# Reuse of loaded stationary operands in the three-product matmuls, with TensorE issued in program order

A Trainium2 kernel in Tile, reviewed for correctness before it was run.

## The reference

~~~python
import math
import jax, jax.numpy as jnp
from jax import lax
import numpy as np
D_MODEL = 1024
BATCH = 1
SEQ = 512
DEPTH = 2
HEAD_DIM = 64
H_A = 8
KV_RANK = 128
H_IDX = 8
D_IDX = 64
TOPK_MAX = 256
H_B = 8
Q_BLOCK = 128
N_BUCKETS = 32
T5_MAX_DIST = 128
G_C = 8
CHUNK = 128
C_WIDTH = G_C * HEAD_DIM
G_D = 8
D_WIDTH = G_D * HEAD_DIM
CONV_W = 3
D_FF = 2816
N_EVEN = (DEPTH + 1) // 2
N_ODD = DEPTH // 2
ALPHA = (2.0 * DEPTH) ** 0.25
BETA = (8.0 * DEPTH) ** -0.25
LN_EPS = 1e-5
EVEN_WIDTHS = (H_A * HEAD_DIM, KV_RANK, H_IDX * D_IDX, D_IDX, H_IDX,
               H_B * HEAD_DIM, H_B * HEAD_DIM, H_B * HEAD_DIM, H_B)
ODD_WIDTHS = (C_WIDTH, C_WIDTH, D_WIDTH, D_WIDTH, D_WIDTH)
EVEN_PROJ = sum(EVEN_WIDTHS)
ODD_PROJ = sum(ODD_WIDTHS)
EVEN_MIX = H_A * HEAD_DIM + H_B * HEAD_DIM
ODD_MIX = C_WIDTH + D_WIDTH
kernel_name = "hybrid_dsa_fox_gmlp_shortconv_trunk"
def _split(h, widths):
    out, off = [], 0
    for w in widths:
        out.append(h[..., off:off + w])
        off += w
    return out
def layer_norm(x, g, b=None):
    xf = x.astype(jnp.float32)
    mu = jnp.mean(xf, axis=-1, keepdims=True)
    xc = xf - mu
    var = jnp.mean(xc * xc, axis=-1, keepdims=True)
    y = xc * lax.rsqrt(var + LN_EPS) * g.astype(jnp.float32)
    if b is not None:
        y = y + b.astype(jnp.float32)
    return y.astype(x.dtype)
def causal_dwconv(z, w):
    width, ch = w.shape
    return lax.conv_general_dilated(
        z, w[:, None, :].astype(z.dtype), window_strides=(1,),
        padding=[(width - 1, 0)], dimension_numbers=('NWC', 'WIO', 'NWC'),
        feature_group_count=ch)
def t5_bucket(dist):
    max_exact = N_BUCKETS // 2
    n = jnp.maximum(dist, 0)
    nf = jnp.maximum(n, 1).astype(jnp.float32)
    large = max_exact + (jnp.log(nf / max_exact) / math.log(T5_MAX_DIST / max_exact)
                         * (N_BUCKETS - max_exact)).astype(jnp.int32)
    large = jnp.minimum(large, N_BUCKETS - 1)
    return jnp.where(n < max_exact, n, large)
def to_blocks(a):
    return jnp.moveaxis(a.reshape(a.shape[0], -1, Q_BLOCK, *a.shape[2:]), 1, 0)
def from_blocks(a):
    a = jnp.moveaxis(a, 0, 1)
    return a.reshape(a.shape[0], -1, *a.shape[3:])
def even_mixer(x, w_in, w_uk, w_uv, b_f, w_o, rel_bias):
    bsz, seq, _ = x.shape
    k_sel = min(TOPK_MAX, seq // 4)
    n_blk = seq // Q_BLOCK
    h = x @ w_in
    q_a, c_kv, q_idx, k_idx, w_idx, q_b, k_b, v_b, f_in = _split(h, EVEN_WIDTHS)
    q_a = q_a.reshape(bsz, seq, H_A, HEAD_DIM)
    q_lat = jnp.einsum('bshd,hrd->bshr', q_a, w_uk) * (HEAD_DIM ** -0.5)
    q_idx = q_idx.reshape(bsz, seq, H_IDX, D_IDX) * (D_IDX ** -0.5)
    w_idx = w_idx * (H_IDX ** -0.5)
    q_b = q_b.reshape(bsz, seq, H_B, HEAD_DIM) * (HEAD_DIM ** -0.5)
    k_b = k_b.reshape(bsz, seq, H_B, HEAD_DIM)
    v_b = v_b.reshape(bsz, seq, H_B, HEAD_DIM)
    log_f = jax.nn.log_sigmoid(f_in.astype(jnp.float32) + b_f.astype(jnp.float32))
    cum_f = jnp.cumsum(log_f, axis=1)
    cum_f_keys = jnp.swapaxes(cum_f, 1, 2)
    key_pos = jnp.arange(seq)
    bidx = jnp.arange(bsz)[:, None, None]
    def block(args):
        i, ql, qi, wi, qb, fq = args
        q_pos = i * Q_BLOCK + jnp.arange(Q_BLOCK)
        causal = key_pos[None, :] <= q_pos[:, None]
        idx = jnp.einsum('bthd,bsd->bths', qi, k_idx)
        score = jnp.einsum('bth,bths->bts', wi, jax.nn.relu(idx)).astype(jnp.float32)
        score = jnp.where(causal[None], score, -jnp.inf)
        _, sel = lax.top_k(score, k_sel)
        valid = sel <= q_pos[None, :, None]
        c_sel = c_kv[bidx, sel]
        la = jnp.einsum('bthr,btkr->bhtk', ql, c_sel).astype(jnp.float32)
        bias = rel_bias[t5_bucket(q_pos[None, :, None] - sel)]
        la = la + jnp.moveaxis(bias, -1, 1).astype(jnp.float32)
        la = jnp.where(valid[:, None], la, -jnp.inf)
        pa = jax.nn.softmax(la, axis=-1).astype(c_sel.dtype)
        oa = jnp.einsum('bhtk,btkr->bthr', pa, c_sel)
        lb = jnp.einsum('bthd,bshd->bhts', qb, k_b).astype(jnp.float32)
        lb = lb + jnp.swapaxes(fq, 1, 2)[..., None] - cum_f_keys[:, :, None, :]
        lb = jnp.where(causal[None, None], lb, -jnp.inf)
        pb = jax.nn.softmax(lb, axis=-1).astype(v_b.dtype)
        ob = jnp.einsum('bhts,bshd->bthd', pb, v_b)
        return oa, ob
    oa, ob = lax.map(block, (jnp.arange(n_blk), to_blocks(q_lat), to_blocks(q_idx),
                             to_blocks(w_idx), to_blocks(q_b), to_blocks(cum_f)))
    o_a = jnp.einsum('bshr,hrd->bshd', from_blocks(oa), w_uv).reshape(bsz, seq, H_A * HEAD_DIM)
    o_b = from_blocks(ob).reshape(bsz, seq, H_B * HEAD_DIM)
    return jnp.concatenate([o_a, o_b], axis=-1) @ w_o
def odd_mixer(x, w_in, sgu_g, sgu_w, sgu_b, conv_w, w_o):
    bsz, seq, _ = x.shape
    h = x @ w_in
    u, v, g_b, g_c, z = _split(h, ODD_WIDTHS)
    u = jax.nn.gelu(u)
    v = layer_norm(jax.nn.gelu(v).reshape(bsz, seq, G_C, HEAD_DIM), sgu_g)
    v = v.reshape(bsz, seq // CHUNK, CHUNK, G_C, HEAD_DIM)
    mix = jnp.einsum('gts,bnsgd->bntgd', jnp.tril(sgu_w), v) + jnp.swapaxes(sgu_b, 0, 1)[:, :, None]
    o_c = u * mix.reshape(bsz, seq, C_WIDTH)
    o_d = g_b * causal_dwconv(g_c * z, conv_w)
    return jnp.concatenate([o_c, o_d], axis=-1) @ w_o
def conv_ffn(x, w_up, conv_w, w_down):
    h = causal_dwconv(x @ w_up, conv_w)
    g, v = jnp.split(h, 2, axis=-1)
    return (jax.nn.silu(g) * v) @ w_down
def setup_inputs(seed: int = 0) -> dict:
    key = jax.random.key(seed)
    ks = jax.random.split(key, 18)
    def nrm(k, shape, scale):
        return jax.random.normal(k, shape, jnp.float32) * scale
    return {
        "x": nrm(ks[0], (BATCH, SEQ, D_MODEL), 1.0),
        "ln_g": 1.0 + nrm(ks[1], (DEPTH, 2, D_MODEL), 0.02),
        "ln_b": nrm(ks[2], (DEPTH, 2, D_MODEL), 0.02),
        "rel_bias": nrm(ks[3], (N_BUCKETS, H_A), 0.5),
        "ev_w_in": nrm(ks[4], (N_EVEN, D_MODEL, EVEN_PROJ), D_MODEL ** -0.5),
        "ev_w_uk": nrm(ks[5], (N_EVEN, H_A, KV_RANK, HEAD_DIM), KV_RANK ** -0.5),
        "ev_w_uv": nrm(ks[6], (N_EVEN, H_A, KV_RANK, HEAD_DIM), KV_RANK ** -0.5),
        "ev_b_f": jax.random.uniform(ks[7], (N_EVEN, H_B), jnp.float32, 1.0, 4.0),
        "ev_w_o": nrm(ks[8], (N_EVEN, EVEN_MIX, D_MODEL), BETA * EVEN_MIX ** -0.5),
        "od_w_in": nrm(ks[9], (N_ODD, D_MODEL, ODD_PROJ), D_MODEL ** -0.5),
        "od_sgu_g": 1.0 + nrm(ks[10], (N_ODD, G_C, HEAD_DIM), 0.02),
        "od_sgu_w": nrm(ks[11], (N_ODD, G_C, CHUNK, CHUNK), CHUNK ** -0.5),
        "od_sgu_b": 1.0 + nrm(ks[12], (N_ODD, G_C, CHUNK), 0.1),
        "od_conv_w": nrm(ks[13], (N_ODD, CONV_W, D_WIDTH), CONV_W ** -0.5),
        "od_w_o": nrm(ks[14], (N_ODD, ODD_MIX, D_MODEL), BETA * ODD_MIX ** -0.5),
        "ffn_w_up": nrm(ks[15], (DEPTH, D_MODEL, 2 * D_FF), D_MODEL ** -0.5),
        "ffn_conv_w": nrm(ks[16], (DEPTH, CONV_W, 2 * D_FF), CONV_W ** -0.5),
        "ffn_w_down": nrm(ks[17], (DEPTH, D_FF, D_MODEL), BETA * D_FF ** -0.5),
    }
def reference(x, ln_g, ln_b, rel_bias, ev_w_in, ev_w_uk, ev_w_uv, ev_b_f, ev_w_o,
              od_w_in, od_sgu_g, od_sgu_w, od_sgu_b, od_conv_w, od_w_o,
              ffn_w_up, ffn_conv_w, ffn_w_down):
    for layer in range(DEPTH):
        j = layer // 2
        if layer % 2 == 0:
            m = even_mixer(x, ev_w_in[j], ev_w_uk[j], ev_w_uv[j], ev_b_f[j], ev_w_o[j], rel_bias)
        else:
            m = odd_mixer(x, od_w_in[j], od_sgu_g[j], od_sgu_w[j], od_sgu_b[j], od_conv_w[j], od_w_o[j])
        x = layer_norm(ALPHA * x + m, ln_g[layer, 0], ln_b[layer, 0])
        f = conv_ffn(x, ffn_w_up[layer], ffn_conv_w[layer], ffn_w_down[layer])
        x = layer_norm(ALPHA * x + f, ln_g[layer, 1], ln_b[layer, 1])
    return x
_drawn_inputs = setup_inputs
def setup_inputs(seed=0):
    import zlib
    import numpy as np
    out = dict(_drawn_inputs(seed))
    spreads = {}
    factors = {'rel_bias': 3.304, 'od_sgu_g': 8.0, 'od_sgu_b': 3.646}
    for name, (base, spread) in spreads.items():
        noise = np.random.default_rng([zlib.crc32(name.encode()), seed]).standard_normal(out[name].shape)
        drawn = base * np.exp(spread * noise) if base else spread * noise
        out[name] = __import__('jax').numpy.asarray(drawn.astype(out[name].dtype))
    for name, factor in factors.items():
        out[name] = (out[name] * factor).astype(out[name].dtype)
    return out
~~~

## The kernel before

This version passed the check below.

~~~python
import math
from contextlib import ExitStack
import numpy as np
import concourse.bass as bass
import concourse.tile as tile
from concourse import mybir
F32 = mybir.dt.float32
FR = mybir.dt.float32r
AF = mybir.ActivationFunctionType
ALU = mybir.AluOpType
PSUM = bass.MemoryType.PSUM
AFTER = mybir.DependencyInfo(mybir.DependencyClass.NoSync, mybir.DependencyReason.DATA)
S = 512
D = 1024
NCH = 4
HD = 64
NH = 8
TOPK = 128
FF = 2816
NFF = FF // 128
ALPHA = float(4.0 ** 0.25)
EPS = 1e-5
BIG = 1e30
TAIL = 4
NORM = ("AAPP", "AADD")
SEQ = ("LBT3S3VN", "LBT2S3VN")
S1, S2, S3, S4 = 4, 3, 1, 2
def _f(ap):
    return ap.bitcast(F32)
dve = [None]
class Stream:
    def __init__(self, nc, src, raw, parts, ahead):
        self.nc, self.src, self.raw, self.parts = nc, src, raw, parts
        self.n = src.shape[0]
        self.ahead = ahead
        self.got = {}
        self.pending = {}
        self.loaded = 0
        self.split_to = 0
        self.hooks = {}
        self.big = {}
    def load_to(self, n):
        while self.loaded < min(n, self.n):
            t = self.raw.tile([128, 1024], F32, name="raw")
            self.nc.sync.dma_start(t, self.src[self.loaded])
            self.pending[self.loaded] = t
            self.loaded += 1
    def _split(self, i):
        nc = self.nc
        self.load_to(i + 1)
        t = self.pending.pop(i)
        if i in self.hooks:
            self.hooks.pop(i)(t)
        if i in self.big:
            q = self.big.pop(i)()
            hi, lo = (q[:, 2 * j:2 * j + 2].rearrange("p a b -> p (a b)") for j in range(2))
        else:
            hi = self.parts.tile([128, 1024], FR, name="whi")
            lo = self.parts.tile([128, 1024], FR, name="wlo")
        nc.scalar.copy(hi, t)
        dve[0] = nc.vector.tensor_tensor(out=lo, in0=t, in1=_f(hi), op=ALU.subtract)
        self.got[i] = (hi, lo)
    def ready(self, n):
        while self.split_to < min(n, self.n):
            self._split(self.split_to)
            self.split_to += 1
    def get(self, i):
        while self.split_to < min(i + 1 + self.ahead, self.n):
            self._split(self.split_to)
            self.split_to += 1
        return self.got.pop(i)
def _body(ctx, tc, A):
    nc = tc.nc
    E = ctx.enter_context
    cst = E(tc.tile_pool(name="cst", bufs=1))
    quads = E(tc.tile_pool(name="quads", bufs=13))
    rawp = E(tc.tile_pool(name="rawp", bufs=3))
    wp = E(tc.tile_pool(name="wp", bufs=3))
    tmp = E(tc.tile_pool(name="tmp", bufs=8))
    sm = E(tc.tile_pool(name="sm", bufs=4))
    ps = E(tc.tile_pool(name="ps", bufs=8, space=PSUM))
    dr = E(tc.tile_pool(name="dr", bufs=1, space=bass.MemoryType.DRAM))
    def bank():
        return ps.tile([128, 512], F32, name="bank")
    def temp():
        return tmp.tile([128, 512], F32, name="temp")
    def quad(dt=FR):
        return quads.tile([128, 4, 512], dt, name="quad")
    ws = Stream(nc, A["ws"], rawp, wp, 2)
    base = [0]
    def unit():
        i = base[0]
        base[0] += 1
        return ws.get(i)
    xq = [[quad(), quad()], [quad(), quad()]]
    ws.load_to(1)
    def load_x(c):
        for j in range(2):
            r = temp()
            k = 2 * c + j
            nc.sync.dma_start(r, A["xT"][:, k])
            hi, lo = xq[0][k // 4][:, k % 4], xq[1][k // 4][:, k % 4]
            nc.scalar.copy(hi, r)
            nc.vector.tensor_tensor(out=lo, in0=r, in1=_f(hi), op=ALU.subtract)
    for c in range(4):
        load_x(c)
    ident = cst.tile([128, 128], F32)
    nc.gpsimd.memset(ident, 1.0)
    nc.gpsimd.affine_select(out=ident, in_=ident, pattern=[[-1, 128]], compare_op=ALU.is_equal,
                            fill=0.0, base=0, channel_multiplier=1)
    mhalf = cst.tile([128, 1], F32)
    nc.vector.memset(mhalf, -0.5)
    mhalf8 = cst.tile([128, 8], F32)
    nc.vector.memset(mhalf8, -0.5)
    bf = cst.tile([128, 1], F32)
    nc.gpsimd.dma_start(bf[64:72], A["b_f"])
    def mm3(out, a, b, first, last):
        nc.tensor.matmul(out, a[0], b[0], start=first, stop=False)
        nc.tensor.matmul(out, a[0], b[1], start=False, stop=False)
        return nc.tensor.matmul(out, a[1], b[0], start=False, stop=last)
    def xk(xt, k, a=0, b=S):
        return xt[0][k // 4][:, k % 4, a:b], xt[1][k // 4][:, k % 4, a:b]
    def wk(w, a, b):
        return w[0][:, a:b], w[1][:, a:b]
    def half(w, xt, p, a, b):
        for k in range(8):
            m = mm3(p[:, a:b], wk(w, k * 128, k * 128 + 128), xk(xt, k, a, b), k == 0, k == 7)
        return m
    def proj(w, xt):
        p = bank()
        half(w, xt, p, 0, S)
        return p
    def proj_steps(w, xt, p):
        for k in range(8):
            mm3(p, wk(w, k * 128, k * 128 + 128), xk(xt, k), k == 0, k == 7)
            yield
    last_mm = [None]
    def proj_t(us, xt, n):
        p = bank()
        for k in range(8):
            o = (k % 2) * 512
            last_mm[0] = mm3(p, xk(xt, k, n * 128, n * 128 + 128), wk(us[k // 2], o, o + 512), k == 0, k == 7)
        return p
    def cut2(hi, lo, p, scale=1.0):
        if scale == 1.0:
            nc.scalar.copy(hi, p)
            dve[0] = nc.vector.tensor_tensor(out=lo, in0=p, in1=_f(hi), op=ALU.subtract)
        else:
            nc.scalar.mul(hi, p, scale)
            dve[0] = nc.vector.scalar_tensor_tensor(out=lo, in0=p, scalar=scale, in1=_f(hi),
                                           op0=ALU.mult, op1=ALU.subtract)
    def load_gb(l, i):
        q = quad(F32)
        for s, src in enumerate((A["ln_g"], A["ln_b"])):
            nc.gpsimd.dma_start(q[:, 2 * s:2 * s + 2].rearrange("p a b -> p (a b)"),
                                src[l, i].partition_broadcast(128))
        return [q[:, j] for j in range(4)]
    def load_res(src, n):
        r = []
        for hf in range(2):
            t = temp()
            nc.gpsimd.dma_start(t, src[n * 128:n * 128 + 128, hf * 512:hf * 512 + 512])
            r.append(t)
        return r
    def ln_chunk(n, ph, res, gb, dst):
        st = sm.tile([128, 2, 6], F32, name="st")
        mv = sm.tile([128, 2], F32, name="mv")
        ve = sm.tile([128, 1], F32, name="ve")
        rs = sm.tile([128, 1], F32, name="rs")
        for hf in range(2):
            nc.vector.scalar_tensor_tensor(out=res[hf], in0=res[hf], scalar=ALPHA, in1=ph[hf],
                                           op0=ALU.mult, op1=ALU.add)
            nc.vector.bn_stats(st[:, hf], res[hf])
        nc.vector.bn_aggr(mv, st)
        nc.vector.tensor_scalar(ve, mv[:, 1:2], EPS, None, op0=ALU.add)
        nc.gpsimd.tensor_tensor(out=rs, in0=ve, in1=mhalf, op=ALU.pow)
        for hf in range(2):
            r = res[hf]
            nc.vector.scalar_tensor_tensor(out=r, in0=r, scalar=mv[:, 0:1], in1=gb[hf],
                                           op0=ALU.subtract, op1=ALU.mult)
            if n < NCH - 1:
                nc.scalar.mul(r, r, rs)
                nc.gpsimd.tensor_tensor(out=r, in0=r, in1=gb[2 + hf], op=ALU.add)
            else:
                nc.vector.scalar_tensor_tensor(out=r, in0=r, scalar=rs, in1=gb[2 + hf],
                                               op0=ALU.mult, op1=ALU.add)
            nc.sync.dma_start(dst[n * 128:n * 128 + 128, hf * 512:hf * 512 + 512], r)
    def ln_turn(n, res, xt, after):
        for hf in range(2):
            r = res[hf]
            p = bank()
            for j in range(4):
                t = nc.tensor.transpose(p[:, j * 128:j * 128 + 128], r[:, j * 128:j * 128 + 128], ident)
                if j == 0 and after is not None:
                    tc.add_manual_dep(t.ins, after.ins.name, AFTER, reason="behind the products that hide the norm")
            c = slice(n * 128, n * 128 + 128)
            cut2(xt[0][hf][:, :, c], xt[1][hf][:, :, c], p.rearrange("p (a b) -> p a b", a=4))
    def out_ln(lhs, nk, res_src, l, i, dst, nbig, last=False):
        pb = [[None, None] for _ in range(NCH)]
        for hf in range(2):
            for n in range(NCH):
                pb[n][hf] = bank()
        head = nk - TAIL
        for k in range(head, nk + (0 if last else nbig)):
            ws.big[base[0] + k] = quad
        for k in range(head):
            w = unit()
            for hf in range(2):
                for n in range(NCH):
                    mm3(pb[n][hf], lhs(k, n), wk(w, hf * 512, hf * 512 + 512), k == 0, False)
        us = [unit() for _ in range(TAIL)]
        gb = load_gb(l, i)
        xt = None if last else [[quad(), quad()], [quad(), quad()]]
        rs = []
        for n in range(NCH):
            rs.append(load_res(res_src, n))
            for hf in range(2):
                for k in range(head, nk):
                    m = mm3(pb[n][hf], lhs(k, n), wk(us[k - head], hf * 512, hf * 512 + 512),
                            k == 0, k == nk - 1)
                if not last and hf == 0 and n >= 2:
                    ln_turn(n - 2, rs[n - 2], xt, m)
            ln_chunk(n, pb[n], rs[n], gb, dst)
            if not last:
                ws.ready(base[0] + n + 1)
        late = None if last else [lambda m, n=n: ln_turn(n, rs[n], xt, m) for n in (2, 3)]
        return xt, late
    def ffn(l, xt, late, res_src, dst, last):
        cw = fcw[l]
        with tc.tile_pool(name=f"ffx{l}", bufs=2) as fx:
            hq = []
            def conv(p, j):
                t = temp()
                nc.scalar.mul(t, p, cw[:, j, 2:3])
                nc.vector.scalar_tensor_tensor(out=t[:, 1:], in0=p[:, :S - 1], scalar=cw[:, j, 1:2], in1=t[:, 1:],
                                               op0=ALU.mult, op1=ALU.add)
                nc.vector.scalar_tensor_tensor(out=t[:, 2:], in0=p[:, :S - 2], scalar=cw[:, j, 0:1], in1=t[:, 2:],
                                               op0=ALU.mult, op1=ALU.add)
                return t
            for i in range(NFF):
                if i % 2 == 0:
                    hq.append(quad() if len(hq) < 9 else fx.tile([128, 4, 512], FR, name="quadx"))
                q = hq[-1]
                if i < 2:
                    if i == 0:
                        first = []
                        for j in range(4):
                            w = unit()
                            p = bank()
                            m = half(w, xt, p, 0, 256)
                            first.append((w, p))
                            if j % 2 == 1:
                                late[j // 2](m)
                        for w, p in first:
                            half(w, xt, p, 256, 512)
                    pg, pv = first[2 * i][1], first[2 * i + 1][1]
                else:
                    pg = proj(unit(), xt)
                    pv = proj(unit(), xt)
                tg = conv(pg, i)
                nc.scalar.activation(tg, tg, AF.Silu)
                tv = conv(pv, NFF + i)
                nc.vector.tensor_tensor(out=tv, in0=tg, in1=tv, op=ALU.mult)
                hi, lo = q[:, i % 2], q[:, 2 + i % 2]
                nc.scalar.copy(hi, tv)
                nc.vector.tensor_tensor(out=lo, in0=tv, in1=_f(hi), op=ALU.subtract)
            def lhs(k, n):
                c = slice(n * 128, n * 128 + 128)
                return hq[k // 2][:, k % 2, c], hq[k // 2][:, 2 + k % 2, c]
            return out_ln(lhs, NFF, res_src, l, 1, dst, 4, last)
    x1 = dr.tile([S, D], F32, name="x1")
    x2 = dr.tile([S, D], F32, name="x2")
    x3 = dr.tile([S, D], F32, name="x3")
    with ExitStack() as m0:
        M = m0.enter_context
        mc = M(tc.tile_pool(name="mc", bufs=1))
        dp = M(tc.tile_pool(name="dp", bufs=3))
        ptp = M(tc.tile_pool(name="ptp", bufs=2))
        OFF = [0, 128, 384, 768]
        misc = quad()
        w = unit()
        p = proj(w, xq)
        cw = temp()
        nc.scalar.copy(cw, p)
        nc.scalar.copy(misc[0:64, 0], p[0:64])
        nc.vector.tensor_tensor(out=misc[0:64, 1], in0=p[0:64], in1=_f(misc[0:64, 0]), op=ALU.subtract)
        nc.scalar.copy(misc[64:128, 0], _f(misc[0:64, 0]))
        nc.vector.tensor_copy(misc[64:128, 1], _f(misc[0:64, 1]))
        z = temp()
        e = temp()
        g = slice(64, 72)
        nc.scalar.activation(z[g], cw[g], AF.Identity, bias=bf[g])
        nc.vector.scalar_tensor_tensor(out=e[g], in0=z[g], scalar=-1.0, in1=z[g], op0=ALU.mult, op1=ALU.max)
        nc.scalar.activation(e[g], e[g], AF.Exp, scale=-1.0)
        nc.scalar.activation(e[g], e[g], AF.Ln, bias=1.0)
        nc.vector.scalar_tensor_tensor(out=z[g], in0=z[g], scalar=0.0, in1=e[g], op0=ALU.min, op1=ALU.subtract)
        nc.vector.memset(e[g], 1.0)
        nc.vector.tensor_tensor_scan(out=cw[g], data0=e[g], data1=z[g], initial=0.0, op0=ALU.mult, op1=ALU.add)
        fk_d = dr.tile([NH, S], F32, name="fk_d")
        nc.gpsimd.dma_start(fk_d, cw[g])
        for k in range(5, 9):
            ws.big[base[0] + k] = quad
        qi = [quad(), quad()]
        for m in range(4):
            p = proj(unit(), xq)
            for s, (a, b) in enumerate(((slice(0, 64), slice(64, 128)), (slice(64, 128), slice(0, 64)))):
                nc.scalar.mul(qi[s][a, m], p[a], float(HD ** -0.5))
                nc.vector.scalar_tensor_tensor(out=qi[s][b, m], in0=p[a], scalar=float(HD ** -0.5),
                                               in1=_f(qi[s][a, m]), op0=ALU.mult, op1=ALU.subtract)
        p = bank()
        for n in range(NCH):
            nc.tensor.transpose(p[:, n * 128:n * 128 + 128], cw[:, n * 128:n * 128 + 128], ident)
        p3 = p.rearrange("p (a b) -> p a b", a=4)
        nfq = mc.tile([128, NCH, NH], F32)
        nc.scalar.mul(nfq, p3[:, :, 64:72], -1.0)
        wi = mc.tile([128, NCH, NH], F32)
        nc.scalar.mul(wi, p3[:, :, 96:104], float(NH ** -0.5))
        p = proj(unit(), xq)
        cut2(misc[:, 2], misc[:, 3], p)
        c_hi, c_lo = misc[:, 2], misc[:, 3]
        oh = temp()
        nc.gpsimd.dma_start(oh[:32], A["onehot"])
        rb = mc.tile([32, NH], F32)
        nc.gpsimd.dma_start(rb, A["rel_bias"])
        p = bank()
        nc.tensor.matmul(p[:NH, :384], rb, oh[:32, :384], start=True, stop=True)
        t = temp()
        nc.scalar.mul(t[:NH, :384], p[:NH, :384], -1.0)
        tb_d = dr.tile([NH, 384], F32, name="tb_d")
        nc.gpsimd.dma_start(tb_d, t[:NH, :384])
        p = bank()
        nc.tensor.matmul(p[:, :NH], oh[:32, 384:512], rb, start=True, stop=True)
        far = mc.tile([128, NH], F32)
        nc.scalar.mul(far, p[:, :NH], -1.0)
        tp_d = dr.tile([NH, 128, 384], F32, name="tp_d")
        nc.gpsimd.dma_start(tp_d, tb_d[:, None, :].to_broadcast([NH, 128, 384]))
        T5 = mc.tile([128, NH, 256], F32)
        nc.gpsimd.dma_start(T5, bass.AP(tensor=tp_d.tensor, offset=tp_d.offset + 127,
                                      ap=[[383, 128], [128 * 384, NH], [1, 256]]))
        nc.gpsimd.affine_select(out=T5[:, :, 128:], in_=T5[:, :, 128:], pattern=[[0, NH], [-1, 128]],
                                compare_op=ALU.is_ge, fill=BIG, base=0, channel_multiplier=1)
        sel = [None] + [mc.tile([128, 128 * (j + 1)], F32, name=f"sel{j}") for j in (1, 2, 3)]
        def scores(j):
            n = 128 * (j + 1)
            for h in range(NH):
                c = slice(j * 128, j * 128 + 128)
                p = bank()
                for s in range(2):
                    nc.tensor.matmul(p[:, :n], qi[h % 2][:, h // 2, c], misc[:, s, :n], start=s == 0, stop=s == 1)
                t = temp()
                nc.scalar.activation(t[:, :n], p[:, :n], AF.Relu)
                s = wi[:, j, h:h + 1]
                if h == 0:
                    nc.vector.tensor_scalar(sel[j], t[:, :n], s, None, op0=ALU.mult)
                else:
                    nc.vector.scalar_tensor_tensor(out=sel[j], in0=t[:, :n], scalar=s, in1=sel[j],
                                                   op0=ALU.mult, op1=ALU.add)
            nc.gpsimd.affine_select(out=sel[j][:, n - 128:], in_=sel[j][:, n - 128:], pattern=[[-1, 128]],
                                    compare_op=ALU.is_ge, fill=-3e38, base=0, channel_multiplier=1)
        def choose():
            for j in (1, 2, 3):
                n = 128 * (j + 1)
                wk2 = temp()
                src = sel[j]
                for r in range(TOPK // 8):
                    m8 = sm.tile([128, 8], F32, name="m8")
                    m = nc.vector.max(out=m8, in_=src)
                    tc.add_manual_dep(m.ins, dve[0].ins.name, AFTER, reason="rounds keep pace with the products")
                    nc.vector.match_replace(out=wk2[:, :n], in_to_replace=m8, in_values=src, imm_value=-3.4e38)
                    src = wk2[:, :n]
                    yield
                nc.vector.tensor_tensor(out=sel[j], in0=wk2[:, :n], in1=sel[j], op=ALU.is_equal)
                nc.gpsimd.tensor_scalar(sel[j], sel[j], BIG, 0.0, op0=ALU.mult, op1=ALU.add)
        for j in (1, 2, 3):
            scores(j)
        bg = choose()
        def step(n=1):
            for _ in range(n):
                next(bg, None)
        us = [unit() for _ in range(4)]
        vB = [quad(), quad()]
        for n in range(NCH):
            p = proj_t(us, xq, n)
            cut2(vB[0][:, n], vB[1][:, n], p)
            step(S1)
        made = {}
        finished = set()
        def pair_b(i):
            q = made[i] = quad()
            if i >= 1:
                ws.big[base[0] + 3] = quad
            for s, scale in ((0, -float(HD ** -0.5)), (2, 1.0)):
                w = unit()
                p = bank()
                for _ in proj_steps(w, xq, p):
                    yield
                cut2(q[:, s], q[:, s + 1], p, scale)
                if i < 2:
                    step(S2)
            finished.add(i)
        ukv = []
        vA = []
        def pair_a(i):
            if i == 0:
                step(100)
            if i == 0:
                ukv.append(unit())
                vA.extend([quad(), quad()])
                for n in range(NCH):
                    p = bank()
                    c = slice(n * 128, n * 128 + 128)
                    mm3(p, (c_hi[:, c], c_lo[:, c]), wk(ukv[0], 512, 1024), True, True)
                    cut2(vA[0][:, n], vA[1][:, n], p)
                    yield
            q = made[4 + i] = quad()
            p = bank()
            mm3(p, wk(ukv[0], i * 128, i * 128 + 128), (c_hi, c_lo), True, True)
            cut2(q[:, 2], q[:, 3], p)
            yield
            w = unit()
            p = bank()
            yield from proj_steps(w, xq, p)
            cut2(q[:, 0], q[:, 1], p, -float(HD ** -0.5))
            finished.add(4 + i)
        fks = []
        def load_fk(h):
            if h < NH:
                fks.append(temp())
                nc.sync.dma_start(fks[-1], fk_d[h].partition_broadcast(128))
        load_fk(0)
        load_fk(1)
        def bias_b(h):
            d = dp.tile([128, 1280], F32, name="d")
            fk = fks.pop(0)
            for j in range(NCH):
                n = 128 * (j + 1)
                o = OFF[j]
                nc.gpsimd.tensor_scalar(d[:, o:o + n], fk[:, :n], 1.0, nfq[:, j, h:h + 1],
                                        op0=ALU.mult, op1=ALU.add)
                nc.gpsimd.affine_select(out=d[:, o + n - 128:o + n], in_=d[:, o + n - 128:o + n],
                                        pattern=[[-1, 128]], compare_op=ALU.is_ge, fill=BIG, base=0,
                                        channel_multiplier=1)
            load_fk(h + 2)
            return d
        def bias_a(h):
            d = dp.tile([128, 1280], F32, name="d")
            nc.gpsimd.tensor_copy(d[:, :128], T5[:, h, 128:])
            for j in (1, 2, 3):
                n = 128 * (j + 1)
                o = OFF[j]
                nc.gpsimd.tensor_tensor(out=d[:, o + n - 256:o + n], in0=sel[j][:, n - 256:], in1=T5[:, h],
                                        op=ALU.add)
                if j > 1:
                    nc.gpsimd.tensor_scalar(d[:, o:o + n - 256], sel[j][:, :n - 256], 1.0, far[:, h:h + 1],
                                            op0=ALU.mult, op1=ALU.add)
            return d
        oq = []
        def dslice(d, j):
            return d[:, OFF[j]:OFF[j] + 128 * (j + 1)]
        st_ = {}
        biases = {}
        def bias(h):
            if h < 16:
                biases[h] = (bias_b if h < 8 else bias_a)(h % 8)
        def logits(h):
            q = made[h // 2]
            d = biases.pop(h)
            r = slice(64 * (h % 2), 64 * (h % 2) + 64)
            b01, b2, b3 = bank(), bank(), bank()
            lg = [b01[:, :128], b01[:, 128:384], b2[:, :384], b3]
            for j in range(NCH):
                n = 128 * (j + 1)
                c = slice(j * 128, j * 128 + 128)
                mm3(lg[j], (q[r, 0, c], q[r, 1, c]), (q[r, 2, :n], q[r, 3, :n]), True, True)
            st_[h] = (d, lg)
        def soft(h):
            d, lg = st_[h]
            mn = sm.tile([128, 4], F32, name="mn")
            den = sm.tile([128, 4], F32, name="den")
            rd = sm.tile([128, 4], F32, name="rd")
            for j in range(NCH):
                dj = dslice(d, j)
                dve[0] = nc.vector.tensor_tensor_reduce(out=dj, in0=lg[j], in1=dj, scale=1.0, scalar=3e38,
                                               op0=ALU.add, op1=ALU.min, accum_out=mn[:, j:j + 1])
                nc.scalar.activation(dj, dj, AF.Exp, bias=mn[:, j:j + 1], scale=-1.0, accum_out=den[:, j:j + 1])
            st_[h] = (d, den, rd)
        def soft2(h):
            d, den, rd = st_[h]
            for js in ((0, 1, 2), (3,)):
                c = slice(js[0], js[-1] + 1)
                nc.vector.reciprocal(rd[:, c], den[:, c])
                for j in js:
                    dj = dslice(d, j)
                    e = NORM[h // 8][j]
                    if e == "A":
                        nc.scalar.mul(dj, dj, rd[:, j:j + 1])
                    elif e == "P":
                        nc.gpsimd.tensor_scalar(dj, dj, rd[:, j:j + 1], 0.0, op0=ALU.mult, op1=ALU.add)
                    else:
                        nc.vector.tensor_scalar(dj, dj, rd[:, j:j + 1], None, op0=ALU.mult)
        def turn(h):
            d = st_[h][0]
            pts = []
            for group in ((0,), (1,), (2, 3)):
                p = bank()
                o0 = 0
                for i in group:
                    for j in range(i, NCH):
                        nc.tensor.transpose(p[:, o0:o0 + 128], d[:, OFF[j] + i * 128:OFF[j] + i * 128 + 128], ident)
                        o0 += 128
                pt = ptp.tile([128, 2, o0], FR, name=f"pt{group[0]}")
                cut2(pt[:, 0], pt[:, 1], p[:, :o0])
                o0 = 0
                for i in group:
                    n = 512 - 128 * i
                    pts.append((i, pt[:, 0, o0:o0 + n], pt[:, 1, o0:o0 + n]))
                    o0 += n
            st_[h] = {i: (a, b) for i, a, b in pts}
        oq = []
        def values(h):
            pts = st_.pop(h)
            if h % 4 == 0:
                oq.append(quad())
            i = h // 2
            o = (oq[-1][:, i % 2], oq[-1][:, 2 + i % 2])
            v = vB if h < 8 else vA
            b0 = 64 * (h % 2)
            r = slice(b0, b0 + 64)
            p = bank()
            m = b0 + 64
            hv = h % 8
            for i in range(NCH):
                f = slice(64 * hv - b0, 64 * hv + 64)
                mm3(p[:m, i * 128:], (v[0][:, i, f], v[1][:, i, f]), pts[i], i == 0, i == NCH - 1)
            cut2(o[0][r], o[1][r], p[r])
        def work():
            for i in range(2, 4):
                yield from pair_b(i)
            for i in range(4):
                yield from pair_a(i)
        for i in range(2):
            for _ in pair_b(i):
                pass
        todo = work()
        def fill(n):
            for _ in range(n):
                next(todo, None)
        bias(0)
        for h in range(17):
            for c in SEQ[h // 8 if h < 16 else 1]:
                if c == "L" and h < 16:
                    while h // 2 not in finished and next(todo, "end") != "end":
                        pass
                    logits(h)
                elif c == "B":
                    bias(h + 1)
                elif c == "S" and h < 16:
                    soft(h)
                    step(S3)
                elif c == "N" and h < 16:
                    soft2(h)
                    step(S4)
                elif c == "T" and h >= 1:
                    turn(h - 1)
                elif c == "V" and h >= 1:
                    values(h - 1)
                elif c.isdigit():
                    fill(int(c))
        def lhs(k, n):
            c = slice(n * 128, n * 128 + 128)
            return oq[k // 2][:, k % 2, c], oq[k // 2][:, 2 + k % 2, c]
        fcw = [None, None]
        for l in range(2):
            fcw[l] = cst.tile([128, 2 * NFF, 3], F32, name=f"fcw{l}")
            nc.gpsimd.dma_start(fcw[l], A["fcw"][l])
        xt, late = out_ln(lhs, 8, A["x"], 0, 0, x1, 2)
    xt, late = ffn(0, xt, late, x1, x2, False)
    with ExitStack() as m1:
        M = m1.enter_context
        mc = M(tc.tile_pool(name="mc1", bufs=1))
        vp = M(tc.tile_pool(name="vp", bufs=2))
        sg = mc.tile([128, 512], F32)
        nc.gpsimd.dma_start(sg, A["sgu_g"].partition_broadcast(128))
        sb = mc.tile([128, NH], F32)
        nc.gpsimd.dma_start(sb, A["sgu_b"])
        ocw = mc.tile([128, 4, 3], F32)
        nc.gpsimd.dma_start(ocw, A["ocw"])
        def mask_w(t):
            nc.gpsimd.affine_select(out=t, in_=t, pattern=[[0, 8], [1, 128]], compare_op=ALU.is_ge,
                                    fill=0.0, base=0, channel_multiplier=-1)
        ws.hooks[base[0] + 8] = mask_w
        us = [unit() for _ in range(4)]
        vq = [quad(), quad()]
        for n in range(NCH):
            p = proj_t(us, xt, n)
            if n < 2:
                late[n](last_mm[0])
            t = vp.tile([128, 8, HD], F32, name="vt")
            nc.scalar.activation(t.rearrange("p a b -> p (a b)"), p, AF.Gelu_apprx_tanh)
            st = sm.tile([128, 8, 6], F32, name="st8")
            mv = sm.tile([128, 8, 2], F32, name="mv8")
            ve = sm.tile([128, 8], F32, name="ve8")
            for gi in range(8):
                nc.vector.bn_stats(st[:, gi], t[:, gi])
                nc.vector.bn_aggr(mv[:, gi], st[:, gi])
            nc.vector.tensor_scalar(ve, mv[:, :, 1], EPS, None, op0=ALU.add)
            nc.gpsimd.tensor_tensor(out=ve, in0=ve, in1=mhalf8, op=ALU.pow)
            for gi in range(8):
                nc.vector.tensor_scalar(t[:, gi], t[:, gi], mv[:, gi, 0:1], ve[:, gi:gi + 1],
                                        op0=ALU.subtract, op1=ALU.mult)
            t = t.rearrange("p a b -> p (a b)")
            nc.vector.tensor_tensor(out=t, in0=t, in1=sg, op=ALU.mult)
            nc.scalar.copy(vq[0][:, n], t)
            nc.vector.tensor_tensor(out=vq[1][:, n], in0=t, in1=_f(vq[0][:, n]), op=ALU.subtract)
        us = [unit() for _ in range(4)]
        uq = quad(F32)
        for n in range(NCH):
            p = proj_t(us, xt, n)
            nc.scalar.activation(uq[:, n], p, AF.Gelu_apprx_tanh)
        w = unit()
        for gp in range(4):
            p = bank()
            for j in range(2):
                gi = 2 * gp + j
                f = slice(gi * HD, gi * HD + HD)
                mm3(p[:, j * 256:j * 256 + 256], wk(w, gi * 128, gi * 128 + 128),
                    (vq[0][:, :, f], vq[1][:, :, f]), True, True)
            for j in range(2):
                gi = 2 * gp + j
                f = slice(gi * HD, gi * HD + HD)
                nc.vector.scalar_tensor_tensor(
                    out=uq[:, :, f], in0=p[:, j * 256:j * 256 + 256].rearrange("p (a b) -> p a b", a=4),
                    scalar=sb[:, gi:gi + 1], in1=uq[:, :, f], op0=ALU.add, op1=ALU.mult)
        oq = [quad() for _ in range(4)]
        for ft in range(4):
            p = bank()
            for n in range(NCH):
                nc.tensor.transpose(p[:, n * 128:n * 128 + 128], uq[:, n, ft * 128:ft * 128 + 128], ident)
            cut2(oq[ft // 2][:, ft % 2], oq[ft // 2][:, 2 + ft % 2], p)
        for i in range(4):
            pz = proj(unit(), xt)
            y = temp()
            nc.scalar.copy(y, pz)
            pc = proj(unit(), xt)
            nc.vector.tensor_tensor(out=y, in0=pc, in1=y, op=ALU.mult)
            t = temp()
            nc.scalar.mul(t, y, ocw[:, i, 2:3])
            for dlt in (1, 2):
                nc.vector.scalar_tensor_tensor(out=t[:, dlt:], in0=y[:, :S - dlt], scalar=ocw[:, i, 2 - dlt:3 - dlt],
                                               in1=t[:, dlt:], op0=ALU.mult, op1=ALU.add)
            pb = proj(unit(), xt)
            nc.vector.tensor_tensor(out=t, in0=pb, in1=t, op=ALU.mult)
            q = oq[2 + i // 2]
            hi, lo = q[:, i % 2], q[:, 2 + i % 2]
            nc.scalar.copy(hi, t)
            nc.vector.tensor_tensor(out=lo, in0=t, in1=_f(hi), op=ALU.subtract)
        def lhs(k, n):
            c = slice(n * 128, n * 128 + 128)
            return oq[k // 2][:, k % 2, c], oq[k // 2][:, 2 + k % 2, c]
        xt, late = out_ln(lhs, 8, x2, 1, 0, x3, 2)
    ffn(1, xt, late, x3, A["out"], True)
def _fm(w):
    m = w.shape[1] // 128
    return w.reshape(8, 128, m, 128).transpose(2, 1, 0, 3).reshape(m, 128, 1024)
def _tm(w):
    return w.reshape(4, 2, 128, 512).transpose(0, 2, 1, 3).reshape(4, 128, 1024)
def _layout(I):
    f = {}
    ev, od = I["ev_w_in"][0], I["od_w_in"][0]
    o = np.cumsum([0, 512, 128, 512, 64, 8, 512, 512, 512, 8])
    q_a, c_kv, q_i, k_i, w_i, q_b, k_b, v_b, f_i = [ev[:, o[i]:o[i + 1]] for i in range(9)]
    zero = np.zeros((1024, 24), np.float32)
    u, v, g_b, g_c, z = [od[:, 512 * i:512 * i + 512] for i in range(5)]
    q_b, k_b, q_a, z, g_c, g_b = [_fm(t) for t in (q_b, k_b, q_a, z, g_c, g_b)]
    w_uk = I["ev_w_uk"][0].transpose(1, 0, 2).reshape(128, 512)
    w_uv = I["ev_w_uv"][0].transpose(1, 0, 2).reshape(128, 512)
    sgu = I["od_sgu_w"][0].transpose(2, 0, 1).reshape(1, 128, 1024)
    parts = [_fm(np.concatenate([k_i, f_i, zero, w_i, zero], 1)), _fm(q_i), _fm(c_kv), _tm(v_b)]
    for i in range(4):
        parts += [q_b[i:i + 1], k_b[i:i + 1]]
    parts += [np.concatenate([w_uk, w_uv], 1)[None], q_a]
    wo = I["ev_w_o"][0].reshape(8, 128, 1024)
    parts += [wo[4:], wo[:4]]
    def ffn(l):
        up = _fm(I["ffn_w_up"][l])
        n = NFF
        inter = np.stack([up[:n], up[n:]], 1).reshape(2 * n, 128, 1024)
        return [inter, I["ffn_w_down"][l].reshape(n, 128, 1024)]
    parts += ffn(0)
    parts += [_tm(v), _tm(u), sgu]
    for i in range(4):
        parts += [z[i:i + 1], g_c[i:i + 1], g_b[i:i + 1]]
    parts += [I["od_w_o"][0].reshape(8, 128, 1024)]
    parts += ffn(1)
    f["ws"] = np.concatenate(parts, 0)
    x = I["x"][0]
    f["x"] = x
    f["xT"] = x.T.reshape(8, 128, S).transpose(1, 0, 2)
    f["ln_g"], f["ln_b"] = I["ln_g"], I["ln_b"]
    f["rel_bias"] = I["rel_bias"]
    f["b_f"] = I["ev_b_f"][0].reshape(NH, 1)
    f["fcw"] = I["ffn_conv_w"].reshape(2, 3, 2 * NFF, 128).transpose(0, 3, 2, 1)
    f["ocw"] = I["od_conv_w"][0].reshape(3, 4, 128).transpose(2, 1, 0)
    f["sgu_g"] = I["od_sgu_g"][0].reshape(512)
    f["sgu_b"] = I["od_sgu_b"][0].T
    oh = np.zeros((32, 512), np.float32)
    for i in range(384):
        n = max(255 - i, 0)
        b = n if n < 16 else min(31, 16 + int(np.log(np.float32(n) / np.float32(16)) / np.float32(math.log(8.0))
                                              * np.float32(16)))
        oh[b, i] = 1.0
    oh[31, 384:] = 1.0
    f["onehot"] = oh
    return {k: np.ascontiguousarray(v, dtype=np.float32) for k, v in f.items()}
def kernel(**inputs):
    import concourse.bacc as _bacc
    from concourse.bass_utils import run_bass_kernel_spmd as _run
    host = _layout({k: np.asarray(v) for k, v in inputs.items()})
    nc = _bacc.Bacc("TRN2", target_bir_lowering=False, num_devices=1)
    arrays, A = {}, {}
    for k, a in host.items():
        arrays[f"in_{k}_dram"] = a
        A[k] = nc.dram_tensor(f"in_{k}_dram", a.shape, mybir.dt.from_np(a.dtype), kind="ExternalInput").ap()
    A["out"] = nc.dram_tensor("out_0_dram", (S, D), F32, kind="ExternalOutput").ap()
    with tile.TileContext(nc, schedule_with_timeline_sim=True) as tc:
        with ExitStack() as ctx:
            _body(ctx, tc, A)
    r = _run(nc, [arrays], core_ids=[0])
    return np.asarray(r.results[0]["out_0_dram"]).reshape(1, S, D)
~~~

## The change

Each fp32-grade product in `mm3` is three float32r matmuls, two of which share a stationary operand. The change builds the second of these as a Matmult with `ldweights=False`, so the array keeps the weights it already holds. `mm6` extends this to both column halves of the output projections: two weight loads serve six matmuls. `manual_schedule` keeps TensorE in program order so nothing comes between a load and its reuse, and `_check_held` verifies this on the finished instruction list.

~~~diff
--- before.py
+++ after.py
@@ -113,12 +113,31 @@
     mhalf8 = cst.tile([128, 8], F32)
     nc.vector.memset(mhalf8, -0.5)
     bf = cst.tile([128, 1], F32)
     nc.gpsimd.dma_start(bf[64:72], A["b_f"])
+    held = []
+    def mm_held(out, lhsT, rhs, stop, start=False):
+        i = mybir.InstMatmult(
+            name=nc.get_next_instruction_name(), engine=mybir.EngineType.PE,
+            ins=[nc.tensor.lower_ap(rhs), nc.tensor.lower_ap(lhsT)], outs=[nc.tensor.lower_ap(out)],
+            start_tensor_calc=start, stop_tensor_calc=stop, tile_size=(128, 128), tile_position=(0, 0),
+            ldweights=False)
+        held.append(i.name)
+        return nc.tensor.add_instruction(i)
     def mm3(out, a, b, first, last):
-        nc.tensor.matmul(out, a[0], b[0], start=first, stop=False)
-        nc.tensor.matmul(out, a[0], b[1], start=False, stop=False)
+        m = nc.tensor.matmul(out, a[0], b[0], start=first, stop=False)
+        if a[0].shape[0] == 128 and a[0].shape[-1] == 128:
+            mm_held(out, a[0], b[1], False)
+        else:
+            nc.tensor.matmul(out, a[0], b[1], start=False, stop=False)
         return nc.tensor.matmul(out, a[1], b[0], start=False, stop=last)
+    def mm6(outs, a, bs, first, last):
+        nc.tensor.matmul(outs[0], a[0], bs[0][0], start=first, stop=False)
+        mm_held(outs[0], a[0], bs[0][1], False)
+        mm_held(outs[1], a[0], bs[1][0], False, first)
+        mm_held(outs[1], a[0], bs[1][1], False)
+        nc.tensor.matmul(outs[0], a[1], bs[0][0], start=False, stop=last)
+        return mm_held(outs[1], a[1], bs[1][0], last)
     def xk(xt, k, a=0, b=S):
         return xt[0][k // 4][:, k % 4, a:b], xt[1][k // 4][:, k % 4, a:b]
     def wk(w, a, b):
         return w[0][:, a:b], w[1][:, a:b]
@@ -202,24 +221,24 @@
                 pb[n][hf] = bank()
         head = nk - TAIL
         for k in range(head, nk + (0 if last else nbig)):
             ws.big[base[0] + k] = quad
+        halves = (slice(0, 512), slice(512, 1024))
+        def both(n, k, w):
+            return mm6(pb[n], lhs(k, n), [wk(w, h.start, h.stop) for h in halves], k == 0, k == nk - 1)
         for k in range(head):
             w = unit()
-            for hf in range(2):
-                for n in range(NCH):
-                    mm3(pb[n][hf], lhs(k, n), wk(w, hf * 512, hf * 512 + 512), k == 0, False)
+            for n in range(NCH):
+                both(n, k, w)
         us = [unit() for _ in range(TAIL)]
         gb = load_gb(l, i)
         xt = None if last else [[quad(), quad()], [quad(), quad()]]
         rs = []
         for n in range(NCH):
             rs.append(load_res(res_src, n))
-            for hf in range(2):
-                for k in range(head, nk):
-                    m = mm3(pb[n][hf], lhs(k, n), wk(us[k - head], hf * 512, hf * 512 + 512),
-                            k == 0, k == nk - 1)
-                if not last and hf == 0 and n >= 2:
+            for k in range(head, nk):
+                m = both(n, k, us[k - head])
+                if not last and k == head + TAIL // 2 - 1 and n >= 2:
                     ln_turn(n - 2, rs[n - 2], xt, m)
             ln_chunk(n, pb[n], rs[n], gb, dst)
             if not last:
                 ws.ready(base[0] + n + 1)
@@ -658,8 +677,9 @@
             c = slice(n * 128, n * 128 + 128)
             return oq[k // 2][:, k % 2, c], oq[k // 2][:, 2 + k % 2, c]
         xt, late = out_ln(lhs, 8, x2, 1, 0, x3, 2)
     ffn(1, xt, late, x3, A["out"], True)
+    return held
 def _fm(w):
     m = w.shape[1] // 128
     return w.reshape(8, 128, m, 128).transpose(2, 1, 0, 3).reshape(m, 128, 1024)
 def _tm(w):
@@ -711,8 +731,18 @@
         oh[b, i] = 1.0
     oh[31, 384:] = 1.0
     f["onehot"] = oh
     return {k: np.ascontiguousarray(v, dtype=np.float32) for k, v in f.items()}
+def _check_held(nc, held):
+    held, before, seen = set(held), None, 0
+    for i in nc.all_instructions():
+        if i.opcode == "Matmult":
+            now = str(i.ins[1])
+            if i.name in held:
+                assert i.ldweights is False and now == before, (i.name, now, before)
+                seen += 1
+            before = now
+    assert seen == len(held)
 def kernel(**inputs):
     import concourse.bacc as _bacc
     from concourse.bass_utils import run_bass_kernel_spmd as _run
     host = _layout({k: np.asarray(v) for k, v in inputs.items()})
@@ -723,7 +753,9 @@
         A[k] = nc.dram_tensor(f"in_{k}_dram", a.shape, mybir.dt.from_np(a.dtype), kind="ExternalInput").ap()
     A["out"] = nc.dram_tensor("out_0_dram", (S, D), F32, kind="ExternalOutput").ap()
     with tile.TileContext(nc, schedule_with_timeline_sim=True) as tc:
         with ExitStack() as ctx:
-            _body(ctx, tc, A)
+            ctx.enter_context(tc.manual_schedule(engines={mybir.EngineType.PE}))
+            held = _body(ctx, tc, A)
+    _check_held(nc, held)
     r = _run(nc, [arrays], core_ids=[0])
     return np.asarray(r.results[0]["out_0_dram"]).reshape(1, S, D)
~~~

## The check

The check is the build for the chip, then a run in the instruction-level simulator with its race detector on. The run must end, and the outputs must be finite and agree with the reference within bounds. The ways it can end:

A. it passes
B. a data race: two accesses to the same memory (SBUF, PSUM or DRAM) that nothing orders, a PSUM bank conflict among them
C. a semaphore race: a wait that different increments can meet, or an increment or clear that is not ordered with a wait and can change what the wait sees
D. deadlock or hang: instructions wait on each other for ever, whether the build finds the cycle, the simulator stops, or the run times out
E. NaN or inf turns up in an output or on the way
F. wrong values: finite, but they differ from the reference by more than the check allows
G. a read of memory that was never written or still holds another tile's data, or an access out of bounds
H. the build refuses the kernel: no space, an operand or instruction that the hardware rules do not allow, or a check of the builder such as low-precision accumulation
I. the chip stops the program with an error

## The review, before the run

**Weight reuse.** In `mm3` the order is load `a[0]`, held `a[0]`, load `a[1]`. In `mm6` it is load `a[0]`, three held, load `a[1]`, one held. Both agree with program order. `ln_turn` transposes fall only between complete groups, and the next group starts with a loading matmul. The 128 by 128 guard excludes the 64-row logits and the 64-wide even-head values. `_check_held` would catch an intruder.

**Accumulation flags.** Each `mm6` output is started once: `outs[0]` by the plain matmul, `outs[1]` by `mm_held(outs[1], a[0], bs[1][0], False, first)`. They lie in separate banks. The last product of each carries `last`. Safe.

**PSUM banks in `out_ln`.** All eight are open through the head. `ln_turn(0)` at n=2 takes banks freed by `ln_chunk(0)`, which precedes it in the code. Safe in a fixed TensorE order.

**Quads after the even mixer.** Once the head matmuls have read `oq[0]` and `oq[1]` for the last time, demand is 2 `oq`, 4 tail units, 2 ahead units, 1 `gb` and 4 `xt`, or 13 against 13. The late `xt` writes are on ScalarE and VectorE. For their slots they wait only for the head matmuls that read `oq[0]` and `oq[1]` last, and no earlier TensorE instruction reads them. Safe.

**`made[4]`.** It is a fourteenth live quad, but only its `cut2` waits, and `logits(7)` frees `made[3]` without needing it. Safe.

**Units in `pair_a`.** `ukv[0]` holds one `whi` slot throughout. Unit 22 waits for unit 20, whose projection comes earlier on TensorE. Safe.

**First four FFN units.** Two are quads. The fourth `whi` tile is lookahead, needed only after unit 2's second half. Safe.

**The four u units of the odd mixer.** This place deserves the least trust. `wp` has `bufs=3`, so there are three `whi` and three `wlo` slots. The preceding `out_ln` call uses `nbig=4`, which marks only the four v units as quads. No `ws.big` entry covers the u units.

The second `us = [unit() for _ in range(4)]` therefore needs u0, u1, u2 and u3 in three slots. All four are used by every `proj_t(us, xt, n)`, through `wk(us[k // 2], o, o + 512)`. For each n, k=0,1 read u0, k=2,3 read u1, k=4,5 read u2 and k=6,7 read u3.

Trace it with TensorE in code order:
- The splits of u0, u1 and u2 take the three slots.
- The split of u3 (`nc.scalar.copy(hi, t)`) waits until one of them is released.
- u0 is first released after n=3, k=1.
- TensorE runs n=0, k=0 to 5, then reaches k=6, which reads u3.
- The n=3 matmuls that would release u0 stand behind k=6 on the same engine.

So k=6 waits for the u3 split, the split waits for u0's slot, and that slot waits for a matmul queued after k=6. Free reordering on ScalarE and VectorE does not help, because every release of u0, u1 or u2 is a later TensorE instruction.

The earlier version survived because the scheduler could move TensorE work. It could run k=0 to 5 for n=0 and k=0,1 for the other three n in separate banks. That frees u0, u3 is split, and the remaining products follow. `tc.manual_schedule(engines={mybir.EngineType.PE})` takes that freedom away. The build should find the cycle when it allocates slots, before `_check_held` or the simulator runs.

The v units do not have this problem, since quads hold all four. The v_b units of the even mixer are covered too, by `range(5, 9)`.

**Remaining doubt.** The hand-built `InstMatmult` might be refused for float32r with `ldweights=False`. `add_instruction` must also return an object with `.ins`, because `ln_turn` reads `after.ins.name`. Numerics match the old products apart from summation order across the two banks, which does not interact.

Chances: A 7%, B 1%, C 1%, D 83%, E 1%, F 2%, G 1%, H 4%, I 0%.

Forecast: D

## The result

The version deadlocked.

~~~text
DeadlockException: Deadlock detected!
Tile whi_5851 (needed by I-5853, InstTensorCopy from kernel.py::60) is waiting for a slot of tag 'whi' (without tag= or offset=, a tile's tag is its name) of pool 'wp' (bufs=3); all of that tag's slots are held by whi_5567, whi_5573, whi_5845.
Tile raw_5973 (needed by I-5974, InstDMACopy from kernel.py::45) is waiting for a slot of tag 'raw' (without tag= or offset=, a tile's tag is its name) of pool 'rawp' (bufs=3); all of that tag's slots are held by raw_5849, raw_5855, raw_5862.
If the tiles on a line above must be live at the same time, raise bufs= for their tag or give some of them another tag.
  line 755, in kernel: with tile.TileContext(nc, schedule_with_timeline_sim=True) as tc:
~~~

## Why

**The fault.** In code order, the four u units of the odd mixer must be live together. They have three slots, and TensorE may no longer leave code order. Two lines do this together:

- `wp = E(tc.tile_pool(name="wp", bufs=3))` gives `whi` three slots. `nbig=4` in the layer 0 call of `out_ln` puts only the four v units into quads, so u0 to u3 all use `whi`.
- `ctx.enter_context(tc.manual_schedule(engines={mybir.EngineType.PE}))` is the new line that fixes TensorE's order.

**Which trip.** The printed numbers fit one shared count of tiles and instructions. An ordinary `_split` takes six: raw, DMA, `whi`, `wlo`, copy, subtract.

- `ahead` is 2, so the last two v `unit()` calls split u0 and u1: whi_5567 and whi_5573, six apart.
- u1's split ends at 5576. Next come the two `vq` quads, four trips of 59 numbers and two `ln_turn` calls of 14, which is 266 in all. u2's raw tile is then 5843 and its `whi` is 5845, as printed.
- u3 is raw_5849 and whi_5851, and its copy is I-5853.
- raw_5855 is the sgu unit. Its `mask_w` hook adds one number, so the next raw tile, for the first z unit, is 5862.
- That split ends at 5867 and the `uq` quad is 5868. Four u trips of 26 bring the count to 5972. `w = unit()` then asks for raw_5973.

**The cycle.** In code order, u3's copy comes before every u matmul. The trip n=0 reads u0, u1, u2 and then u3, at k=6 and 7. The first slot comes free at n=3, k=1, after u0's last read.

The n=0, k=6 matmul waits for u3's split. That split waits for a slot of u0, u1 or u2. The matmuls that would free one stand behind n=0, k=6 on TensorE.

The raw line follows from this. u3's raw tile waits for its copy. The sgu and first z splits come later in the same tag, so all three raw slots stay full.

The version before had the same three slots and passed, with TensorE free to be reordered. Running the early products of later n before n=0, k=6 breaks the cycle. Which order it actually took is not shown.

**What is not involved.** `mm_held`, `mm6` and `_check_held` are not what makes the cycle: plain matmuls held to the same order would wait in the same way. They are the reason the order was fixed, so dropping `manual_schedule` alone would leave nothing to keep held matmuls next to their loads.

**Repair, not run.** Pass 5 instead of 4 for `nbig` in `return out_ln(lhs, NFF, res_src, l, 1, dst, 4, last)`; the last layer ignores the value. u0 then lives in a quad, and u1, u2 and u3 fill the three `whi` slots. The sgu split waits for u1, whose readers all come before the sgu products. Quads at that point are four `xt`, four v, u0 and two `vq`, or 11 of 13. The tail units and `gb` are freed by earlier work. This removes the cycle rather than silencing the report.

The tool's hint, a fourth `wp` buffer, costs 8 KiB per partition. The global pools take at least 156 KiB and the even mixer about 48 KiB more. The Trainium skill's SBUF page puts the usable space at about 208 KiB, so it probably does not fit (not run).

**Not settled.** The build stopped here. Whether the held matmuls are accepted or compute correctly, and whether another cycle lies later, is not shown.

## On a chip

The build stops inside the `TileContext` exit, so no program reaches a chip. By the code, the same waits carried out on hardware would hang, since n=0, k=6 needs a copy that itself needs later TensorE work. No chip run is shown.

## The review in hindsight

The review was right in both letter and place. The deciding step was comparing which units had `ws.big` entries. v_b has `range(5, 9)` and the v units have `nbig=4`, but "No `ws.big` entry covers the u units."

It then took the reads of `wk(us[k // 2], o, o + 512)` in order and found that u0 is "first released after n=3, k=1", behind the k=6 read of u3. It also asked what had saved the earlier version and named the freedom that `manual_schedule` removes. The printed tile numbers count out to exactly those units.

One loose sentence had no effect on the forecast. It says the numerics match "apart from summation order across the two banks". Within each bank the order of products is unchanged, so there is no difference in summation order at all.

The second line of the message, about `raw`, was not foreseen. It is a consequence of the same wait.

## What to carry to other kernels

When a change pins an engine to code order, recount every rotating buffer that engine reads, because a pool that was too small may have worked only through reordering. For each loop, list the tiles read before the first release and compare that number with `bufs`. On an engine held to code order, an outer loop of two or more trips that reads the same N tiles on every trip needs N slots, however long the loop is. Before following a hint to raise `bufs`, add up the space per partition.
